# A change to a kernel

A Trainium2 kernel in raw Bass. Each change is traced through the code before it is run; then its result is given, and at the end why.

## The inputs

From the reference program:

~~~python
D_MODEL = 1024
BATCH = 1
SEQ = 512
DEPTH = 2
D_MIX = 1024
MLA_HEADS = 8
QK_NOPE = 64
QK_ROPE = 32
QK_HEAD = QK_NOPE + QK_ROPE
V_HEAD = 64
Q_LORA = 384
KV_LORA = 256
MLA_WIDTH = MLA_HEADS * V_HEAD
ROPE_THETA = 10000.0
Q_BLOCK = 128
POOL_WINDOWS = (2, 4, 8, 16)
POOL_GROUPS = len(POOL_WINDOWS)
POOL_WIDTH = D_MIX - MLA_WIDTH
POOL_GROUP_DIM = POOL_WIDTH // POOL_GROUPS
D_IN = Q_LORA + KV_LORA + QK_ROPE + POOL_WIDTH
D_FF = 2816
EPS = 1e-6
kernel_name = "hybrid_mla_pool_macaron_encoder"
_drawn_inputs = setup_inputs
def setup_inputs(seed: int = 0) -> dict:
    key = jax.random.key(seed)
    ks = jax.random.split(key, 20)
    f32 = jnp.float32
    def w(k, shape, fan_in):
        return jax.random.normal(k, shape, f32) * (fan_in ** -0.5)
    def gain(k, shape):
        return 1.0 + 0.02 * jax.random.normal(k, shape, f32)
    return {
        "x": jax.random.normal(ks[0], (BATCH, SEQ, D_MODEL), f32),
        "ffn1_norm": gain(ks[1], (DEPTH, D_MODEL)),
        "ffn1_w_gu": w(ks[2], (DEPTH, D_MODEL, 2 * D_FF), D_MODEL),
        "ffn1_w_down": w(ks[3], (DEPTH, D_FF, D_MODEL), D_FF),
        "mix_norm": gain(ks[4], (DEPTH, D_MODEL)),
        "w_in": w(ks[5], (DEPTH, D_MODEL, D_IN), D_MODEL),
        "q_lat_norm": gain(ks[6], (DEPTH, Q_LORA)),
        "kv_lat_norm": gain(ks[7], (DEPTH, KV_LORA)),
        "w_uq": w(ks[8], (DEPTH, Q_LORA, MLA_HEADS * QK_HEAD), Q_LORA),
        "w_uk": w(ks[9], (DEPTH, KV_LORA, MLA_HEADS * QK_NOPE), KV_LORA),
        "w_uv": w(ks[10], (DEPTH, KV_LORA, MLA_HEADS * V_HEAD), KV_LORA),
        "q_norm": gain(ks[11], (DEPTH, QK_HEAD)),
        "k_norm": gain(ks[12], (DEPTH, QK_HEAD)),
        "w_pool": w(ks[13], (DEPTH, POOL_GROUPS, POOL_GROUP_DIM, POOL_GROUP_DIM), POOL_GROUP_DIM),
        "pool_scale": gain(ks[14], (DEPTH, POOL_WIDTH)),
        "w_out": w(ks[15], (DEPTH, D_MIX, D_MODEL), D_MIX),
        "ffn2_norm": gain(ks[16], (DEPTH, D_MODEL)),
        "ffn2_w_gu": w(ks[17], (DEPTH, D_MODEL, 2 * D_FF), D_MODEL),
        "ffn2_w_down": w(ks[18], (DEPTH, D_FF, D_MODEL), D_FF),
    }
def setup_inputs(seed=0):
    import zlib
    import numpy as np
    out = dict(_drawn_inputs(seed))
    spreads = {}
    factors = {'ffn1_norm': 4.879,
     'mix_norm': 3.926,
     'q_lat_norm': 8.0,
     'kv_lat_norm': 8.0,
     'q_norm': 8.0,
     'k_norm': 8.0,
     'pool_scale': 4.023,
     'ffn2_norm': 6.246}
    for name, (base, spread) in spreads.items():
        noise = np.random.default_rng([zlib.crc32(name.encode()), seed]).standard_normal(out[name].shape)
        drawn = base * np.exp(spread * noise) if base else spread * noise
        out[name] = __import__('jax').numpy.asarray(drawn.astype(out[name].dtype))
    for name, factor in factors.items():
        out[name] = (out[name] * factor).astype(out[name].dtype)
    return out
~~~

## The kernel

This version passes the check below. Parts that the changes do not touch are left out, as marked.

~~~python
from contextlib import ExitStack
import concourse.bass as bass
from concourse import mybir
F32 = mybir.dt.float32
F32R = mybir.dt.float32r
ACT = mybir.ActivationFunctionType
ALU = mybir.AluOpType
AX_X = mybir.AxisListType.X
P = 128
EPS = 1e-6
QK_NOPE, QK_ROPE, V_HEAD = 64, 32, 64
QK = QK_NOPE + QK_ROPE
PAD = 8
RING = 2
BANKS = 4
def build_trunk(nc, x_in, ffn1_norm, ffn1_w_gu, ffn1_w_down, mix_norm, w_in, q_lat_norm, kv_lat_norm,
                w_uq, w_uk, w_uv, q_norm, k_norm, w_pool, pool_scale, w_out,
                ffn2_norm, ffn2_w_gu, ffn2_w_down, rope_cos, rope_sin, pool_edge, y_out):
    _, S, D = x_in.shape
    DEPTH = ffn1_w_gu.shape[0]
    F = ffn1_w_down.shape[1]
    QL, KVL = w_uq.shape[1], w_uk.shape[1]
    HEADS = w_uq.shape[2] // QK
    PG = w_pool.shape[1]
    DT, TT, FT = D // P, S // P, F // P
    QT, KT = QL // P, KVL // P
    CAT = HEADS * V_HEAD // P
    O_KV, O_PE, O_POOL = QL, QL + KVL, QL + KVL + QK_ROPE
# ... lines 29 to 32 left out
    FFN_PAIRS = FT + len(CHUNKS) * DT // 2
    MIX_PAIRS, OUT_PAIRS = 8, DT // 2
    MIX_GROUPS = 10 + 4 + 4 + 6 + 4
    PAIR_MIX = FFN_PAIRS
# ... lines 37 to 39 left out
    GROUP_MIX = 2 * FFN_PAIRS
    GROUP_UK = GROUP_MIX + 10
    GROUP_UV, GROUP_UQ, GROUP_POOL = GROUP_UK + 4, GROUP_UK + 8, GROUP_UK + 14
    GROUP_OUT = GROUP_MIX + MIX_GROUPS
    GROUP_FFN2 = GROUP_OUT + 2 * DT
    GROUPS = GROUP_FFN2 + 2 * FFN_PAIRS
    ACT_GROUPS = GROUP_POOL - GROUP_UK
    DVE_GROUPS = GROUPS - ACT_GROUPS
    assert PAIRS % RING == 0 and PAIR_MIX % RING == 0 and PAIR_FFN2 % RING == 0
    assert GROUPS % BANKS == 0 and GROUP_MIX % BANKS == 0 and GROUP_FFN2 % BANKS == 0 and GROUP_OUT % BANKS == 0
    NORMS = 5
    N_FFN1, N_MIX, N_KVL, N_QL, N_FFN2 = range(NORMS)
    V_FFN1, V_MIX, V_FFN2 = 0, DT, 2 * DT
    V_KVL = 3 * DT
    V_QL = V_KVL + KT
    V_PS = V_QL + QT
    V_QN, V_KN, V_QPE, V_KPE = V_PS + PG, V_PS + PG + 1, V_PS + PG + 2, V_PS + PG + 3
    VECS = V_KPE + 1
# ... lines 58 to 61 left out
    with ExitStack() as ctx:
        TB = 4 * S
# ... lines 64 to 67 left out
        def place(name, shape, dt, at=None):
            size = 4
            for n in shape[1:]:
                size *= n
            if at is None:
                at = used[0]
                used[0] += (size + 31) // 32 * 32
                assert used[0] <= arena_bytes, name
            return nc.alloc_sbuf_tensor_at(name, shape, dt, offset=base + at), at
        w_raw = [place(f"w_raw{b}", [P, 2048], F32)[0] for b in range(RING)]
        w_hi = [place(f"w_hi{b}", [P, 2048], F32R)[0] for b in range(RING)]
        w_lo = [place(f"w_lo{b}", [P, 2048], F32R)[0] for b in range(RING)]
# ... lines 80 to 92 stand in the diff
        gate = [place(f"gate{i}", [P, S], F32, at_q + i * TB)[0] for i in range(2)]
        up = [place(f"up{i}", [P, S], F32, at_q + (2 + i) * TB)[0] for i in range(2)]
        silu = [place(f"silu{i}", [P, S], F32, at_q + (4 + i) * TB)[0] for i in range(2)]
        hid = [place(f"hid{i}", [P, S], F32, at_q + (6 + i) * TB)[0] for i in range(2)]
        PW = S + 2 * PAD
        zp, _ = place("zp", [P, PG, PW], F32, at_q)
        win_a, _ = place("win_a", [P, PW], F32, at_q + 4 * 4 * PW)
        win_b, _ = place("win_b", [P, PW], F32, at_q + 5 * 4 * PW)
        win_s, _ = place("win_s", [P, PW], F32, at_q + 6 * 4 * PW)
        assert 7 * 4 * PW <= HEADS * TB
        x_tok, _ = place("x_tok", [P, TT, D], F32, at_k)
        y_tok, _ = place("y_tok", [P, TT, D], F32, at_k)
        prob, at_a = place("prob", [P, 2, TT, S], F32)
        z, _ = place("z", [P, QT + KT, S], F32, at_a)
        q_pe, _ = place("q_pe", [P, 2, S], F32, at_a)
        rot_a, _ = place("rot_a", [P, S], F32, at_a + 2 * TB)
        rot_b, _ = place("rot_b", [P, S], F32, at_a + 3 * TB)
        k_pe, _ = place("k_pe", [P, S], F32, at_a + 5 * TB)
        sumsq_l = [place(f"sumsq_l{i}", [P, S], F32, at_a + (6 + i) * TB)[0] for i in range(2)]
        cos_t, _ = place("cos_t", [P, S], F32)
        sin_t, _ = place("sin_t", [P, S], F32)
        k_rot, _ = place("k_rot", [P, S], F32)
        rstd_x, _ = place("rstd_x", [P, S], F32)
        rstd_l, _ = place("rstd_l", [P, S], F32)
        sumsq_x, _ = place("sumsq_x", [P, S], F32)
        square, _ = place("square", [P, S], F32)
        ones, _ = place("ones", [P, P], F32)
        ident, _ = place("ident", [P, P], F32)
        gain_rows, _ = place("gain_rows", [P, P], F32)
        gains, _ = place("gains", [P, P], F32)
        gains_qk, _ = place("gains_qk", [P, DEPTH], F32)
        edge, _ = place("edge", [P, PG, 2 * PAD], F32)
        eps_t, _ = place("eps_t", [P, 2], F32)
        k_rstd, _ = place("k_rstd", [P, HEADS * TT], F32)
        q_rstd, _ = place("q_rstd", [P, HEADS * TT], F32)
        row_max, _ = place("row_max", [P, 2, TT], F32)
        neg_max, _ = place("neg_max", [P, 2, TT], F32)
        row_sum, _ = place("row_sum", [P, 2, TT], F32)
        row_inv, _ = place("row_inv", [P, 2, TT], F32)
        psum = ctx.enter_context(nc.psum_tensor("psum", [P, 8, S], F32))
        bank = [psum[:, i, :] for i in range(8)]
        SUMS, SPREAD, TRANS, OUT = 4, 5, 4, 7
        def sem(name):
            return ctx.enter_context(nc.semaphore(name))
# ... lines 137 to 140 left out
        raw_loaded = [sem(f"raw_loaded{b}") for b in range(RING)]
        hi_split, lo_split = sem("hi_split"), sem("lo_split")
        acc_done, evac_done, evac_act = sem("acc_done"), sem("evac_done"), sem("evac_act")
        x_done, xg_hi_done, xg_lo_done = sem("x_done"), sem("xg_hi_done"), sem("xg_lo_done")
        pool_step = sem("pool_step")
        sumsq_done, sums_done, rms_done, rstd_done = sem("sumsq_done"), sem("sums_done"), sem("rms_done"), sem("rstd_done")
        silu_done, hid_done, h_hi_done, h_lo_done = sem("silu_done"), sem("hid_done"), sem("h_hi_done"), sem("h_lo_done")
# ... lines 148 to 156 stand in the diff
        inv_done, prob_done, prob_dve, trans_done = sem("inv_done"), sem("prob_done"), sem("prob_dve"), sem("trans_done")
        pt_hi_done, pt_lo_done, pt_used = sem("pt_hi_done"), sem("pt_lo_done"), sem("pt_used")
        o_hi_done, o_lo_done = sem("o_hi_done"), sem("o_lo_done")
        C_TRANS, C_PTLO, C_PTUSED, C_OLO = 2 * TT, 3, TT, 1
        def rows(w):
            return w.rearrange("l (k p) n -> l p k n", p=P)
        def gain(l, c):
            return gains[:, bass.ds(l * VECS + c, 1)]
        def pairs_of(buf, width, blocks=8, at=0):
# ... lines 166 to 177 left out
        def wait_evac(eng, l, g, back=0):
            start, add = (g, 0) if isinstance(g, int) else g
            if GROUP_UK <= start - back < GROUP_POOL:
                eng.wait_ge(evac_act, l * ACT_GROUPS + start - back - GROUP_UK + 1)
            else:
                skipped = ACT_GROUPS if start - back >= GROUP_POOL else 0
                eng.wait_ge(evac_done, l * DVE_GROUPS + (start - back - skipped + 1 + BANKS) + add)
# ... lines 185 to 196 left out
            return out
        def wait_x(eng, l, n, d):
            if n == 0:
                eng.wait_ge(x_done, d + 1)
# ... lines 201 to 207 stand in the diff
            for t in range(TT):
                sp.dma_start(x_tok[:, t, :], x_in[0, t * P:(t + 1) * P, :]).then_inc(x_loaded, 16)
            sp.dma_start(cos_t[:, :], rope_cos).then_inc(const_loaded, 16)
            sp.dma_start(sin_t[:, :], rope_sin).then_inc(const_loaded, 16)
            sp.dma_start(edge[:, :, :].rearrange("p g n -> p (g n)"), pool_edge).then_inc(const_loaded, 16)
            def wait_free(l, p):
                sp.wait_ge(lo_split, l * PAIRS + p + 1)
            def load_columns(l, p, b, w, r0, blocks, col, width=256):
                wait_free(l, p)
                half = blocks // 2
                dst = pairs_of(w_raw[b], width, blocks)
                for k in (half, 0):
                    sp.dma_start(dst[:, k:k + half, :],
                                 rows(w)[l, :, r0 + k:r0 + k + half, col]).then_inc(raw_loaded[b], 16)
            def load_ffn(l, p0, w_gu, w_down):
                for c, n in enumerate(CHUNKS):
# ... lines 224 to 227 left out
                    with sp.Fori(0, DT // 4) as i:
                        for b in range(2):
                            load_columns(l, pc + n + 2 * i + b, b, w_down, f0 // P, n,
                                         bass.ds(512 * i + 256 * b, 256))
            with sp.Fori(0, DEPTH) as l:
# ... lines 233 to 245 stand in the diff
                    sp.dma_start(w_raw[p % RING][:, at:at + 1024].rearrange("p (k n) -> p k n", k=KT),
                                 rows(w)[l]).then_inc(raw_loaded[p % RING], 16)
                p += 1
                wait_free(l, p)
                for k in range(2):
                    sp.dma_start(w_raw[p % RING][:, 1024 * k:1024 * k + HEADS * QK],
                                 rows(w_uq)[l, :, k, :]).then_inc(raw_loaded[p % RING], 16)
# ... lines 253 to 257 left out
                for n in range(OUT_PAIRS):
                    r0, c0 = (CAT, 0)[n // 2], 512 * (n % 2)
# ... lines 260 to 266 left out
        def _(act):
# ... lines 268 to 289 left out
            def split_hi_at(l, p):
                split_hi(l, p % RING, 32 * (p // RING + 1), used_at(p - RING) if p >= RING else None, p)
            def rms(l, n, dst, width):
                act.wait_ge(sums_done, l * NORMS + n + 1)
                nc.scalar.activation(dst[:, :], bank[SUMS][:, :], ACT.Sqrt, bias=eps_t[:, 0:1],
                                     scale=1.0 / width).then_inc(rms_done, 1)
# ... lines 296 to 334 left out
                gain_x(0, 0, V_FFN1, d)
            with act.Fori(0, DEPTH) as l:
                for p in range(RING):
                    split_hi_at(l, p)
# ... lines 339 to 354 stand in the diff
                    act.wait_ge(acc_done, l * GROUPS + g + 1)
                    for dst, rows_ in parts:
# ... lines 357 to 406 stand in the diff
                        last = nc.scalar.activation(h_hi[0:QK, o + s:o + s + 1, :], src[0:QK, ix, :], ACT.Copy)
                    last.then_inc(qk_hi, 1)
                def exponent(h, s, t):
                    act.wait_ge(trans_done, l * 32 + 4 * h + 4)
                    act.wait_ge(neg_done, l * 16 + 2 * h + t // 2 + 1)
                    col = bass.ds(4 * h + t, 1)
                    nc.scalar.activation(prob[:, s, t, :], bank[t][:, :], ACT.Exp, bias=neg_max[:, s, t:t + 1],
                                         scale=q_rstd[:, col], accum_out=row_sum[:, s, t:t + 1]).then_inc(exp_done, 1)
# ... lines 415 to 421 left out
                def head_pair(hp, last):
                    for s in range(2):
# ... lines 424 to 440 left out
                        nc.scalar.activation(xg_hi[64 * s:64 * s + 64, bass.ds(CAT + hp, 1), :],
                                             bank[OUT][64 * s:64 * s + 64, :].rearrange("p (o s) -> p o s", o=1),
                                             ACT.Copy).then_inc(o_hi_done, 1)
                act.wait_ge(q_filled, l * HEADS + HEADS)
                for h in range(2):
# ... lines 446 to 451 stand in the diff
                for t in range(TT):
                    exponent(0, 0, t)
                with act.Fori(0, HEADS // 2 - 1) as hp:
                    head_pair(hp, False)
# ... lines 456 to 466 left out
        def _(pe):
# ... lines 468 to 481 left out
            def mm3(out, whi, wlo, xhi, xlo, first, last):
                nc.tensor.matmul(out, whi, xhi, start=first, stop=False)
                nc.tensor.matmul(out, whi, xlo, start=False, stop=False)
                return nc.tensor.matmul(out, wlo, xhi, start=False, stop=last)
            def wait_pair(l, p):
                pe.wait_ge(lo_split, l * PAIRS + p + 1 + RING)
            def wait_bank(l, g):
                wait_evac(pe, l, g, BANKS)
            def sums(l, n, src):
                pe.wait_ge(sumsq_done, l * NORMS + n + 1)
                if n == N_QL:
                    pe.wait_ge(rms_done, l * NORMS + n)
                nc.tensor.matmul(bank[SUMS][:, :], ones[:, :], src[:, :], start=True, stop=True).then_inc(sums_done, 1)
# ... lines 495 to 531 left out
                                            range(n), wait_h if b + j == 0 else nothing, blocks=n)
            with pe.Fori(0, DEPTH) as l:
                ffn(l, 0, 0, 0, N_FFN1, 0)
                g = GROUP_MIX
# ... lines 536 to 550 stand in the diff
                pe.wait_ge(lat_lo, l * (QT + KT) + KT)
                for r in range(4):
                    wait_bank(l, GROUP_UK + r)
                    for k in range(KT):
                        c0 = 512 * k + P * r
# ... lines 556 to 561 stand in the diff
                        c_hi, c_lo = (h[:, k, t * P:(t + 1) * P] for h in (h_hi, h_lo))
# ... lines 563 to 614 stand in the diff
                    p = PAIR_OUT + 2 * half + d // 4
                    if d % 4 == 0:
# ... lines 617 to 633 stand in the diff
                    if first:
                        wait_bank(l, GROUP_OUT + DT + t)
                    else:
                        pe.wait_ge(exp_done, l * 32 + 4 * h - 4 + t + 1)
                    mm3(bank[t][:, :], h_hi[0:QK, s, t * P:(t + 1) * P], h_lo[0:QK, s, t * P:(t + 1) * P],
                        h_hi[0:QK, 2 + s, :], h_lo[0:QK, 2 + s, :], True, True).then_inc(scores_done, 1)
# ... lines 640 to 695 left out
        def _(dve):
# ... lines 697 to 721 left out
            def split_lo(l, p, b):
                dve.wait_ge(hi_split, l * PAIRS + p + 1 + RING)
                for (src, dst), (_, hi) in zip(split_parts(p, w_raw[b], w_lo[b]), split_parts(p, w_raw[b], w_hi[b])):
                    last = V.tensor_tensor(dst, src, hi.bitcast(F32), ALU.subtract)
                last.then_inc(lo_split, 1)
            def split_lo_at(l, p):
                split_lo(l, p, p % RING)
# ... lines 729 to 733 left out
            def rstd(l, n, dst):
                dve.wait_ge(rms_done, l * NORMS + n + 1)
                V.reciprocal(dst[:, :], dst[:, :]).then_inc(rstd_done, 1)
            def wait_rstd(l, n):
                dve.wait_ge(rstd_done, l * NORMS + n + 1)
# ... lines 739 to 788 left out
            with dve.Fori(0, DEPTH) as l:
# ... lines 790 to 797 left out
                rstd(l, N_MIX, rstd_x)
                wait_rstd(l, N_MIX)
                M = GROUP_MIX
                ALL = slice(0, P)
# ... lines 802 to 835 stand in the diff
                    link(V.stream_shuffle(tmp, scaled, swap))
# ... lines 837 to 886 stand in the diff
                    dve.wait_ge(scores_done, l * 32 + 4 * h + t + n)
                    V.reduce_max(row_max[:, s, t:t + n], psum[:, t:t + n, :], AX_X).then_inc(max_done, 1)
                def negate(h, s, i):
                    dve.wait_ge(max_done, l * 24 + 3 * h + (1, 3)[i])
                    V.scalar_tensor_tensor(out=neg_max[:, s, 2 * i:2 * i + 2], in0=row_max[:, s, 2 * i:2 * i + 2], scalar=-1.0,
                                           in1=q_rstd[:, bass.ds(4 * h + 2 * i, 2)], op0=ALU.mult,
                                           op1=ALU.mult).then_inc(neg_done, 1)
# ... lines 894 to 954 left out
        def _(pool):
            G = nc.gpsimd
# ... lines 957 to 965 left out
            def sum_squares(l, tiles, total, wait, base):
                for n, t in enumerate(tiles):
                    wait(n)
                    sq = G.tensor_tensor(total[:, :] if n == 0 else square[:, :], t, t, ALU.mult)
                    if n:
                        link(l, sq, base)
                        last = G.tensor_tensor(total[:, :], total[:, :], square[:, :], ALU.add)
                        if n < len(tiles) - 1:
                            link(l, last, base)
                    else:
                        first = sq
                        link(l, first, base)
                last.then_inc(sumsq_done, 1)
# ... lines 979 to 982 left out
            B = 1 + step[0]
            assert step[0] == X_LINKS
            step[0] = 0
            with pool.Fori(0, DEPTH) as l:
# ... lines 987 to 996 stand in the diff
                        lo, hi = a + s0, b - s1
                        final = n == g
                        dst = win_s if final else (win_a, win_b)[n % 2]
                        if final and g >= 1:
                            pool.wait_ge(mixed_done, l * PG + g)
                        src0 = src[:, lo - s0:hi - s0]
                        src1 = src[:, lo + s1:hi + s1]
                        link(l, G.tensor_tensor(dst[:, lo:hi], src0, src1, ALU.add), B)
                        src, a, b = dst, lo, hi
# ... lines 1006 to 1020 stand in the diff
                    for src, o in ((q_all, 0), (k_all, 2)):
                        last = G.tensor_tensor(h_lo[0:QK, o + s:o + s + 1, :], src[0:QK, ix, :],
                                               h_hi[0:QK, o + s:o + s + 1, :].bitcast(F32), ALU.subtract)
# ... lines 1024 to 1088 left out
~~~

## The check

Each version is built for the chip and then run in the instruction-level simulator with its race detector on. The run must end, and the outputs must be finite and agree with the reference within bounds. A version can fail by a data race, a semaphore race, a deadlock, NaN or inf, wrong values, a read of memory that it has not written, or a refusal by the build. The simulator fills memory that was never written with NaN and refuses most reads of bytes that still belong to an earlier tile. The race detector takes semaphore waits and drains, with what follows from them, as order. Queue order serves between TensorE's matmuls and transposes, except in the row-tile case below; on another engine it does not order a compute instruction's write after an earlier compute instruction's read, whatever the distance. It also counts as data races, when nothing orders them, two engines on one PSUM bank and 32-partition quadrant, reads included; two matmuls from different row tiles of one tiling mode into one bank and quadrant; and two Pool instructions in which different Q7 cores both read or both write the same 16 partitions, the cores being counted from each operand's start partition. A wait on an engine's compute instruction covers its earlier compute instructions. Most reads of SBUF or PSUM bytes last written under another tensor's name are refused, padding included.

## Change 1, to the kernel above

~~~diff
--- before.py
+++ after.py
@@ -80,13 +80,17 @@
         x, _ = place("x", [P, DT, S], F32)
         xg_hi, at_xg_hi = place("xg_hi", [P, DT, S], F32R)
         xg_lo, at_xg_lo = place("xg_lo", [P, DT, S], F32R)
-        sq_k = [place(f"sq_k{i}", [P, S], F32, at_xg_hi + i * TB)[0] for i in range(2)]
-        sq_q = [place(f"sq_q{i}", [P, S], F32, at_xg_hi + (2 + i) * TB)[0] for i in range(2)]
+        sq_k = [place(f"sq_k{i}", [P, S], F32, at_xg_hi + i * TB)[0] for i in range(4)]
         q_rope, _ = place("q_rope", [P, 2, S], F32, at_xg_lo + 2 * TB)
-        h_hi, _ = place("h_hi", [P, 8, S], F32R)
-        h_lo, _ = place("h_lo", [P, 8, S], F32R)
-        v_hi, _ = place("v_hi", [P, TT, P], F32R)
-        v_lo, _ = place("v_lo", [P, TT, P], F32R)
+        h_hi, at_h_hi = place("h_hi", [P, 8, S], F32R)
+        h_lo, at_h_lo = place("h_lo", [P, 8, S], F32R)
+        sq_q = [place(f"sq_q{i}", [P, S], F32, (at_h_hi, at_h_lo)[i // 4] + (4 + i % 4) * TB)[0] for i in range(HEADS)]
+        v_hi, at_v_hi = place("v_hi", [P, TT, P], F32R)
+        v_lo, at_v_lo = place("v_lo", [P, TT, P], F32R)
+        mix3_hi, _ = place("mix3_hi", [P, S], F32R, at_v_hi)
+        mix3_lo, _ = place("mix3_lo", [P, S], F32R, at_v_lo)
+        mix_hi = [h_hi[:, QT + KT + g, :] for g in range(PG - 1)] + [mix3_hi[:, :]]
+        mix_lo = [h_lo[:, QT + KT + g, :] for g in range(PG - 1)] + [mix3_lo[:, :]]
         q_all, at_q = place("q_all", [P, HEADS, S], F32)
         k_all, at_k = place("k_all", [P, HEADS, S], F32)
         v_all, _ = place("v_all", [P, TT, HEADS * V_HEAD], F32)
@@ -148,9 +152,9 @@
         dve_step = sem("dve_step")
         lat_scaled, lat_hi, lat_lo = sem("lat_scaled"), sem("lat_hi"), sem("lat_lo")
         windowed, mixed_done, mixed_hi, mixed_lo = sem("windowed"), sem("mixed_done"), sem("mixed_hi"), sem("mixed_lo")
-        pooled_hi, pooled_lo = sem("pooled_hi"), sem("pooled_lo")
+        pooled_hi, q_sq_rope = sem("pooled_hi"), sem("q_sq_rope")
         k_rope_done, k_filled, q_rope_done, q_filled = sem("k_rope_done"), sem("k_filled"), sem("q_rope_done"), sem("q_filled")
-        k_sq, q_sq, head_sums, root_done, factor_done = sem("k_sq"), sem("q_sq"), sem("head_sums"), sem("root_done"), sem("factor_done")
+        k_sq, k_sq_rope, q_sq, head_sums, root_done, factor_done = sem("k_sq"), sem("k_sq_rope"), sem("q_sq"), sem("head_sums"), sem("root_done"), sem("factor_done")
         k_spread, k_normed = sem("k_spread"), sem("k_normed")
         qk_hi, qk_lo, v_hi_done, v_lo_done = sem("qk_hi"), sem("qk_lo"), sem("v_hi_done"), sem("v_lo_done")
         scores_done, max_done, neg_done, exp_done = sem("scores_done"), sem("max_done"), sem("neg_done"), sem("exp_done")
@@ -201,7 +205,8 @@
             else:
                 end = (GROUP_MIX, GROUP_FFN2, GROUPS)[n - 1]
                 wait_evac(eng, l, end - DT + d)
-        pooled = [place(f"pooled{i}", [P, S], F32, at_a + (4 + 2 * i) * TB)[0] for i in range(2)]
+        M_POOL, M_PE, M_Q = KT, KT + PG, KT + PG + 1
+        Q_ORDER = (2, 0, 1)
         block = ctx.enter_context(nc.Block())
         @block.sync
         def _(sp):
@@ -233,13 +238,13 @@
                 load_ffn(l, 0, ffn1_w_gu, ffn1_w_down)
                 p = PAIR_MIX
                 load_columns(l, p, p % RING, w_in, 0, DT, slice(O_KV, O_KV + 256))
-                load_columns(l, p + 1, (p + 1) % RING, w_in, 0, DT, slice(0, 256))
-                wait_free(l, p + 2)
-                for at, col, width in ((0, 256, P), (1024, O_PE - QK_NOPE, QK)):
-                    sp.dma_start(w_raw[p % RING][:, at:at + DT * width].rearrange("p (k n) -> p k n", k=DT),
-                                 rows(w_in)[l, :, :, col:col + width]).then_inc(raw_loaded[p % RING], 16)
-                load_columns(l, p + 3, (p + 3) % RING, w_in, 0, DT, slice(O_POOL, O_POOL + 256))
-                load_columns(l, p + 4, p % RING, w_in, 0, DT, slice(O_POOL + 256, O_POOL + 512))
+                load_columns(l, p + 1, (p + 1) % RING, w_in, 0, DT, slice(O_POOL, O_POOL + 256))
+                load_columns(l, p + 2, p % RING, w_in, 0, DT, slice(O_POOL + 256, O_POOL + 512))
+                wait_free(l, p + 3)
+                for at, col, width in ((0, O_PE - QK_NOPE, QK), (1024, 256, P)):
+                    sp.dma_start(w_raw[(p + 3) % RING][:, at:at + DT * width].rearrange("p (k n) -> p k n", k=DT),
+                                 rows(w_in)[l, :, :, col:col + width]).then_inc(raw_loaded[(p + 3) % RING], 16)
+                load_columns(l, p + 4, p % RING, w_in, 0, DT, slice(0, 256))
                 p += 5
                 wait_free(l, p)
                 for at, w in ((0, w_uk), (1024, w_uv)):
@@ -339,16 +344,25 @@
                 ffn(l, 0, 0, 0, N_FFN1, 1, V_MIX, False)
                 rms(l, N_MIX, rstd_x, D)
                 split_hi_at(l, PAIR_MIX + 2)
-                def latent_hi(n, t0, width):
-                    for t in range(t0, t0 + width):
-                        act.wait_ge(lat_scaled, l * (QT + KT) + t + 1)
+                def latent_hi(n, tiles):
+                    for i, t in enumerate(tiles):
+                        act.wait_ge(lat_scaled, l * (QT + KT) + (0 if n == N_KVL else KT) + i + 1)
                         nc.scalar.activation(h_hi[:, t, :], z[:, t, :], ACT.Copy, scale=gain(l, V_KVL + t)).then_inc(lat_hi, 1)
                 rms(l, N_KVL, rstd_l, KVL)
-                latent_hi(N_KVL, 0, KT)
-                for p in (PAIR_MIX + 3, PAIR_MIX + 4):
-                    split_hi_at(l, p)
-                rms(l, N_QL, rstd_l, QL)
-                latent_hi(N_QL, KT, QT)
+                latent_hi(N_KVL, range(KT))
+                split_hi_at(l, PAIR_MIX + 3)
+                def mixed(g):
+                    act.wait_ge(mixed_done, l * PG + g + 1)
+                    nc.scalar.activation(mix_hi[g], zp[:, g, PAD:PAD + S], ACT.Copy).then_inc(mixed_hi, 1)
+                mixed(0)
+                split_hi_at(l, PAIR_MIX + 4)
+                mixed(1)
+                mixed(2)
+                act.wait_ge(k_rope_done, l + 1)
+                nc.scalar.activation(k_all[QK_NOPE:QK, :, :],
+                                     k_rot[QK_NOPE:QK, :].rearrange("p (o s) -> p o s", o=1).to_broadcast([QK_ROPE, HEADS, S]),
+                                     ACT.Copy).then_inc(k_filled, 1)
+                mixed(3)
                 for p in (PAIR_MIX + 5, PAIR_MIX + 6):
                     split_hi_at(l, p)
                 def take_group(g, *parts):
@@ -357,50 +371,49 @@
                         last = nc.scalar.activation(dst, bank[g % BANKS][rows_, :], ACT.Copy)
                     last.then_inc(evac_act, 1)
                 LOW, HIGH, ALL = slice(0, 64), slice(64, P), slice(0, P)
+                def take_keys(r):
+                    take_group(GROUP_UK + r, (k_all[0:64, 2 * r, :], LOW), (k_all[0:64, 2 * r + 1, :], HIGH))
+                def take_values(t):
+                    take_group(GROUP_UV + t, (v_all[:, t, :], ALL))
                 act.wait_ge(acc_done, l * GROUPS + GROUP_UK)
-                act.wait_ge(k_rope_done, l + 1)
-                for i in range(2):
-                    nc.scalar.activation(sq_k[i][QK_NOPE:QK, :], k_pe[QK_NOPE:QK, :], ACT.Square).then_inc(k_filled, 1)
+                for i in range(4):
+                    nc.scalar.activation(sq_k[i][QK_NOPE:QK, :], k_pe[QK_NOPE:QK, :], ACT.Square).then_inc(k_sq_rope, 1)
+                    if i % 2:
+                        take_keys(i // 2)
+                rms(l, N_QL, rstd_l, QL)
+                take_keys(2)
+                take_keys(3)
+                take_values(0)
+                latent_hi(N_QL, [KT + t for t in Q_ORDER])
+                for t in range(1, TT):
+                    take_values(t)
+                split_hi_at(l, PAIR_MIX + 7)
+                act.wait_ge(mixed_lo, l * PG + PG)
+                for r in range(2):
+                    take_group(GROUP_UQ + r, (q_pe[:, r, :], ALL))
                 for r in range(4):
-                    take_group(GROUP_UK + r, (k_all[0:64, 2 * r, :], LOW), (k_all[0:64, 2 * r + 1, :], HIGH))
-                for t in range(TT):
-                    take_group(GROUP_UV + t, (v_all[:, t, :], ALL))
-                split_hi_at(l, PAIR_MIX + 7)
-                nc.scalar.activation(k_all[QK_NOPE:QK, :, :],
-                                     k_rot[QK_NOPE:QK, :].rearrange("p (o s) -> p o s", o=1).to_broadcast([QK_ROPE, HEADS, S]),
-                                     ACT.Copy).then_inc(k_filled, 1)
-                for g in range(PG):
-                    act.wait_ge(mixed_done, l * PG + g + 1)
-                    nc.scalar.activation(xg_hi[:, CAT + g, :], zp[:, g, PAD:PAD + S], ACT.Copy).then_inc(mixed_hi, 1)
-                act.wait_ge(mixed_lo, l * PG + PG)
-                for r in range(4):
-                    take_group(GROUP_UQ + r, (q_all[0:64, 2 * r, :], LOW), (q_all[0:64, 2 * r + 1, :], HIGH))
-                for r in range(2):
-                    take_group(GROUP_UQ + 4 + r, (q_pe[:, r, :], ALL))
+                    take_group(GROUP_UQ + 2 + r, (q_all[0:64, 2 * r, :], LOW), (q_all[0:64, 2 * r + 1, :], HIGH))
                 split_hi_at(l, PAIR_MIX + 8)
                 def head_root(n, dst, eps, scale):
                     act.wait_ge(head_sums, l * 2 * HEADS + (n + 1) * HEADS)
                     nc.scalar.activation(dst[:, :], bank[SUMS][:, n * 32:n * 32 + 32], ACT.Sqrt,
                                          bias=eps_t[:, eps:eps + 1], scale=scale).then_inc(root_done, 1)
+                for g in range(PG):
+                    act.wait_ge(acc_done, l * GROUPS + GROUP_POOL + g + 1)
+                    nc.scalar.activation(xg_hi[:, CAT + g, :], bank[(GROUP_POOL + g) % BANKS][:, :], ACT.Copy,
+                                         scale=gain(l, V_PS + g)).then_inc(pooled_hi, 1)
+                split_hi_at(l, PAIR_MIX + 9)
                 head_root(0, k_rstd, 0, 1.0 / QK)
-                for g in range(PG):
-                    wait_evac(act, l, GROUP_POOL + g)
-                    nc.scalar.activation(xg_hi[:, CAT + g, :], pooled[g % 2][:, :], ACT.Copy).then_inc(pooled_hi, 1)
                 act.wait_ge(evac_act, l * ACT_GROUPS + ACT_GROUPS)
                 for h in range(HEADS):
                     j = h % 4
-                    if h >= 2:
-                        act.wait_ge(head_sums, l * 2 * HEADS + HEADS + h - 1)
-                    nc.scalar.activation(sq_q[h % 2][0:QK_NOPE, :], q_all[0:QK_NOPE, h, :], ACT.Square)
-                    nc.scalar.activation(sq_q[h % 2][QK_NOPE:QK, :], q_pe[32 * j:32 * j + 32, h // 4, :],
-                                         ACT.Square).then_inc(q_sq, 1)
-                split_hi_at(l, PAIR_MIX + 9)
+                    nc.scalar.activation(sq_q[h][QK_NOPE:QK, :], q_pe[32 * j:32 * j + 32, h // 4, :],
+                                         ACT.Square).then_inc(q_sq_rope, 1)
                 act.wait_ge(q_rope_done, 2 * l + 2)
-                for h in range(HEADS):
-                    j = h % 4
-                    nc.scalar.activation(q_all[QK_NOPE:QK, h, :], q_rope[32 * j:32 * j + 32, h // 4, :],
-                                         ACT.Copy).then_inc(q_filled, 1)
-                head_root(1, q_rstd, 1, 1.0)
+                for j in range(4):
+                    for h in (j, j + 4):
+                        nc.scalar.activation(q_all[QK_NOPE:QK, h, :], q_rope[32 * j:32 * j + 32, h // 4, :],
+                                             ACT.Copy).then_inc(q_filled, 1)
                 def split_qk(h, s):
                     ix = slice(h, h + 1) if isinstance(h, int) else bass.ds(h, 1)
                     for src, o in ((q_all, 0), (k_all, 2)):
@@ -446,6 +459,7 @@
                     act.wait_ge(k_normed, l * HEADS + h + 1)
                     split_qk(h, h)
                 split_hi_at(l, PAIR_MIX + 10)
+                head_root(1, q_rstd, 1, 1.0)
                 split_hi_at(l, PAIR_MIX + 11)
                 act.wait_ge(k_normed, l * HEADS + HEADS)
                 act.wait_ge(factor_done, 2 * l + 2)
@@ -536,15 +550,13 @@
                 for p in range(5):
                     wait_pair(l, PAIR_MIX + p)
                     for j in range(2):
-                        c0, width, at, cols = (P * j, 256, 0, P) if p != 2 else (0, (P, QK)[j], 1024 * j, (P, QK)[j])
+                        c0, width, at, cols = (P * j, 256, 0, P) if p != 3 else (0, (QK, P)[j], 1024 * j, (QK, P)[j])
                         column_tile(l, g, g % BANKS, (PAIR_MIX + p) % RING, c0, width, xg_hi, xg_lo, range(DT),
                                     wait_xg(l, 1) if g == GROUP_MIX else nothing, cols=cols, at=at)
                         if g == GROUP_MIX:
                             sums(l, N_MIX, sumsq_x)
                         if g == GROUP_MIX + 3:
                             sums(l, N_KVL, sumsq_l[0])
-                        if g == GROUP_MIX + 6:
-                            sums(l, N_QL, sumsq_l[1])
                         g += 1
                 b = (PAIR_MIX + 5) % RING
                 wait_pair(l, PAIR_MIX + 5)
@@ -556,6 +568,8 @@
                         last = mm3(bank[(GROUP_UK + r) % BANKS][:, :], w_hi[b][:, c0:c0 + P], w_lo[b][:, c0:c0 + P],
                                    h_hi[:, k, :], h_lo[:, k, :], k == 0, k == KT - 1)
                     last.then_inc(acc_done, 1)
+                    if r == 2:
+                        sums(l, N_QL, sumsq_l[1])
                 for t in range(TT):
                     wait_bank(l, GROUP_UV + t)
                     for k in range(KT):
@@ -563,52 +577,48 @@
                         wv_hi, wv_lo = (w[b][:, 1024 + 512 * k:1536 + 512 * k] for w in (w_hi, w_lo))
                         last = mm3(bank[(GROUP_UV + t) % BANKS][:, :], c_hi, c_lo, wv_hi, wv_lo, k == 0, k == KT - 1)
                     last.then_inc(acc_done, 1)
+                def head_sum(n, h):
+                    for squares in ((k_sq, k_sq_rope), (q_sq, q_sq_rope))[n]:
+                        pe.wait_ge(squares, l * HEADS + h + 1 if squares is not k_sq_rope else 4 * l + 4)
+                    sq = sq_q[h] if n else sq_k[h % 4]
+                    for t in range(TT):
+                        col = n * 32 + h * TT + t
+                        last = nc.tensor.matmul(bank[SUMS][:, col:col + 1], sq[0:QK, t * P:(t + 1) * P],
+                                                ones[0:QK, 0:1], start=True, stop=True)
+                    last.then_inc(head_sums, 1)
+                pe.wait_ge(rms_done, l * NORMS + N_QL + 1)
+                for h in range(4):
+                    head_sum(0, h)
                 b0, b1 = (PAIR_MIX + 6) % RING, (PAIR_MIX + 7) % RING
                 def uq(k, r):
-                    bb, c0 = (b0, 1024 * k) if k < 2 else (b1, 0)
-                    return [w[bb][:, c0 + P * r:c0 + P * r + P] for w in (w_hi, w_lo)]
+                    b, c0 = (b0, 1024 * k) if k < 2 else (b1, 0)
+                    c0 += (4, 5, 0, 1, 2, 3)[r] * P
+                    if k == 0:
+                        wait_bank(l, GROUP_UQ + r)
+                    last = mm3(bank[(GROUP_UQ + r) % BANKS][:, :], w_hi[b][:, c0:c0 + P], w_lo[b][:, c0:c0 + P],
+                               h_hi[:, KT + k, :], h_lo[:, KT + k, :], k == 0, k == QT - 1)
+                    if k == QT - 1:
+                        last.then_inc(acc_done, 1)
                 wait_pair(l, PAIR_MIX + 6)
                 pe.wait_ge(lat_lo, l * (QT + KT) + QT + KT)
                 for k in range(QT):
                     if k == 2:
                         wait_pair(l, PAIR_MIX + 7)
                     for r in range(4):
-                        if k == 0:
-                            wait_bank(l, GROUP_UQ + r)
-                        last = mm3(bank[(GROUP_UQ + r) % BANKS][:, :], *uq(k, r), h_hi[:, KT + k, :], h_lo[:, KT + k, :],
-                                   k == 0, k == QT - 1)
-                        if k == QT - 1:
-                            last.then_inc(acc_done, 1)
+                        uq(k, r)
                 for r in (4, 5):
-                    wait_bank(l, GROUP_UQ + r)
                     for k in range(QT):
-                        last = mm3(bank[(GROUP_UQ + r) % BANKS][:, :], *uq(k, r), h_hi[:, KT + k, :], h_lo[:, KT + k, :],
-                                   k == 0, k == QT - 1)
-                    last.then_inc(acc_done, 1)
-                def head_sum(n, h):
-                    if n == 0:
-                        pe.wait_ge(k_sq, l * HEADS + h + 1)
-                        pe.wait_ge(k_filled, 3 * l + 2)
-                    else:
-                        pe.wait_ge(q_sq, l * HEADS + h + 1)
-                    sq = (sq_k, sq_q)[n]
-                    for t in range(TT):
-                        col = n * 32 + h * TT + t
-                        last = nc.tensor.matmul(bank[SUMS][:, col:col + 1], sq[h % 2][0:QK, t * P:(t + 1) * P],
-                                                ones[0:QK, 0:1], start=True, stop=True)
-                    last.then_inc(head_sums, 1)
-                for h in range(HEADS):
-                    head_sum(0, h)
+                        uq(k, r)
                 for g in range(PG):
                     wait_bank(l, GROUP_POOL + g)
                     pe.wait_ge(mixed_lo, l * PG + g + 1)
                     c0 = 1024 + P * g
                     mm3(bank[(GROUP_POOL + g) % BANKS][:, :], w_hi[b1][:, c0:c0 + P], w_lo[b1][:, c0:c0 + P],
-                        xg_hi[:, CAT + g, :], xg_lo[:, CAT + g, :], True, True).then_inc(acc_done, 1)
-                for h in range(HEADS):
-                    head_sum(1, h)
+                        mix_hi[g], mix_lo[g], True, True).then_inc(acc_done, 1)
+                for h in range(4, HEADS):
+                    head_sum(0, h)
                 def wait_pooled(k):
-                    pe.wait_ge(pooled_lo, l * PG + k - CAT + 1)
+                    wait_evac(pe, l, GROUP_POOL + k - CAT)
                 def wait_attended(k):
                     pe.wait_ge(o_lo_done, l * HEADS + 2 * (k - CAT) + 2 + C_OLO)
                 def project(half, d, ready):
@@ -617,17 +627,23 @@
                         wait_pair(l, p)
                     column_tile(l, GROUP_OUT + DT * half + d, d % BANKS, p % RING, P * (d % 4), 512, xg_hi, xg_lo,
                                 range(CAT, DT), ready if d == 0 else nothing, blocks=4)
-                for d in range(DT):
-                    project(0, d, wait_pooled)
+                def spread(h):
                     pe.wait_ge(factor_done, 2 * l + 1)
-                    if d >= 2:
-                        pe.wait_ge(k_normed, l * HEADS + d - 1)
+                    if h >= 2:
+                        pe.wait_ge(k_normed, l * HEADS + h - 1)
                     for t in range(TT):
-                        col = d * TT + t
-                        last = nc.tensor.matmul(bank[SPREAD + d % 2][0:QK, t * P:(t + 1) * P],
+                        col = h * TT + t
+                        last = nc.tensor.matmul(bank[SPREAD + h % 2][0:QK, t * P:(t + 1) * P],
                                                 k_rstd[:, col:col + 1].to_broadcast([P, QK]), ident[:, :],
                                                 start=True, stop=True)
                     last.then_inc(k_spread, 1)
+                for d in range(DT):
+                    project(0, d, wait_pooled)
+                    for h in (2 * (d % 4), 2 * (d % 4) + 1):
+                        if d < 4:
+                            spread(h)
+                        else:
+                            head_sum(1, h)
                 def scores(h, s, t, first=False):
                     if t == 0:
                         pe.wait_ge(qk_lo, l * 8 + h + 1)
@@ -802,34 +818,25 @@
                 def scale_group(m, dst, rows_=ALL):
                     wait_group(l, M + m)
                     V.tensor_tensor(dst, bank[(M + m) % BANKS][rows_, :], rstd_x[rows_, :], ALU.mult).then_inc(evac_done, 1)
-                def latent(t0, width):
-                    for t in range(t0, t0 + width):
+                def scale_latents(tiles):
+                    for t in tiles:
                         V.tensor_tensor(z[:, t, :], z[:, t, :], rstd_l[:, :], ALU.mult).then_inc(lat_scaled, 1)
-                    for t in range(t0, t0 + width):
-                        dve.wait_ge(lat_scaled, l * (QT + KT) + t + 1)
-                        dve.wait_ge(lat_hi, l * (QT + KT) + t + 1)
+                def latents_lo(n0, tiles):
+                    for i, t in enumerate(tiles):
+                        dve.wait_ge(lat_scaled, l * (QT + KT) + n0 + i + 1)
+                        dve.wait_ge(lat_hi, l * (QT + KT) + n0 + i + 1)
                         V.scalar_tensor_tensor(out=h_lo[:, t, :], in0=z[:, t, :], scalar=gain(l, V_KVL + t),
                                                in1=h_hi[:, t, :].bitcast(F32), op0=ALU.mult, op1=ALU.subtract).then_inc(lat_lo, 1)
-                for t in range(KT):
-                    scale_group(t, z[:, t, :])
-                split_lo_at(l, PAIR_MIX + 2)
-                scale_group(2, z[:, KT, :])
-                scale_group(3, z[:, KT + 1, :])
-                rstd(l, N_KVL, rstd_l)
-                wait_rstd(l, N_KVL)
-                latent(0, KT)
-                split_lo_at(l, PAIR_MIX + 3)
-                scale_group(4, z[:, KT + 2, :])
-                scale_group(5, k_pe[QK_NOPE:QK, :], slice(QK_NOPE, QK))
-                split_lo_at(l, PAIR_MIX + 4)
-                for side in (slice(0, PAD), slice(PAD + S, PW)):
-                    V.memset(zp[:, :, side], 0.0)
-                scale_group(6, zp[:, 0, PAD:PAD + S])
-                rstd(l, N_QL, rstd_l)
-                wait_rstd(l, N_QL)
-                latent(KT, QT)
-                scale_group(7, zp[:, 1, PAD:PAD + S])
-                split_lo_at(l, PAIR_MIX + 5)
+                def scale_pool(g):
+                    scale_group(M_POOL + g, zp[:, g, PAD:PAD + S])
+                def mix(g):
+                    dve.wait_ge(windowed, l * PG + g + 1)
+                    V.scalar_tensor_tensor(out=zp[:, g, PAD:PAD + S], in0=win_s[:, PAD:PAD + S], scalar=0.5 ** (g + 1),
+                                           in1=zp[:, g, PAD:PAD + S], op0=ALU.mult, op1=ALU.subtract).then_inc(mixed_done, 1)
+                def mix_split(g):
+                    dve.wait_ge(mixed_done, l * PG + g + 1)
+                    dve.wait_ge(mixed_hi, l * PG + g + 1)
+                    V.tensor_tensor(mix_lo[g], zp[:, g, PAD:PAD + S], mix_hi[g].bitcast(F32), ALU.subtract).then_inc(mixed_lo, 1)
                 def rope(dst, src, g, scaled, tmp, rows_):
                     link(V.tensor_scalar(scaled, src, g, None, ALU.mult))
                     V.tensor_tensor(dst, scaled, cos_t[rows_, :], ALU.mult)
@@ -837,50 +844,71 @@
                     link(V.tensor_tensor(tmp, tmp, sin_t[rows_, :], ALU.mult))
                     return V.tensor_tensor(dst, dst, tmp, ALU.add)
                 R = slice(QK_NOPE, QK)
+                for t in range(KT):
+                    scale_group(t, z[:, t, :])
+                split_lo_at(l, PAIR_MIX + 2)
+                for side in (slice(0, PAD), slice(PAD + S, PW)):
+                    V.memset(zp[:, :, side], 0.0)
+                scale_pool(0)
+                scale_pool(1)
+                rstd(l, N_KVL, rstd_l)
+                wait_rstd(l, N_KVL)
+                scale_latents(range(KT))
+                latents_lo(0, range(KT))
+                split_lo_at(l, PAIR_MIX + 3)
+                scale_pool(2)
+                mix(0)
+                scale_pool(3)
+                mix_split(0)
+                split_lo_at(l, PAIR_MIX + 4)
+                mix(1)
+                scale_group(M_PE, k_pe[R, :], R)
+                dve.wait_ge(evac_done, l * DVE_GROUPS + GROUP_MIX + M_PE + 1 + BANKS)
+                rope(k_rot[R, :], k_pe[R, :], gains[R, bass.ds(l * VECS + V_KPE, 1)], k_all[R, 0, :], k_all[R, 1, :], R).then_inc(k_rope_done, 1)
+                mix_split(1)
+                mix(2)
+                scale_group(M_Q, z[:, KT + Q_ORDER[0], :])
+                mix_split(2)
+                mix(3)
+                scale_group(M_Q + 1, z[:, KT + Q_ORDER[1], :])
+                mix_split(3)
+                split_lo_at(l, PAIR_MIX + 5)
+                scale_group(M_Q + 2, z[:, KT + Q_ORDER[2], :])
+                split_lo_at(l, PAIR_MIX + 6)
+                rstd(l, N_QL, rstd_l)
+                wait_rstd(l, N_QL)
+                scale_latents([KT + t for t in Q_ORDER])
+                latents_lo(KT, [KT + t for t in Q_ORDER])
+                split_lo_at(l, PAIR_MIX + 7)
                 dve.wait_ge(lat_lo, l * (QT + KT) + QT + KT)
-                rope(k_rot[R, :], k_pe[R, :], gains[R, bass.ds(l * VECS + V_KPE, 1)], rot_a[R, :], rot_b[R, :], R).then_inc(k_rope_done, 1)
-                scale_group(8, zp[:, 2, PAD:PAD + S])
-                scale_group(9, zp[:, 3, PAD:PAD + S])
-                split_lo_at(l, PAIR_MIX + 6)
-                dve.wait_ge(evac_done, l * DVE_GROUPS + GROUP_UK + BANKS)
-                for g in range(PG):
-                    dve.wait_ge(windowed, l * PG + g + 1)
-                    V.scalar_tensor_tensor(out=zp[:, g, PAD:PAD + S], in0=win_s[:, PAD:PAD + S], scalar=0.5 ** (g + 1),
-                                           in1=zp[:, g, PAD:PAD + S], op0=ALU.mult, op1=ALU.subtract).then_inc(mixed_done, 1)
-                    if g == 0:
-                        split_lo_at(l, PAIR_MIX + 7)
-                for g in range(PG):
-                    dve.wait_ge(mixed_done, l * PG + g + 1)
-                    dve.wait_ge(mixed_hi, l * PG + g + 1)
-                    V.tensor_tensor(xg_lo[:, CAT + g, :], zp[:, g, PAD:PAD + S], xg_hi[:, CAT + g, :].bitcast(F32),
-                                    ALU.subtract).then_inc(mixed_lo, 1)
-                split_lo_at(l, PAIR_MIX + 8)
-                dve.wait_ge(evac_act, l * ACT_GROUPS + ACT_GROUPS)
                 for r in range(2):
+                    wait_evac(dve, l, GROUP_UQ + r)
                     rope(q_rope[:, r, :], q_pe[:, r, :], gain(l, V_QPE), rot_a[:, :], rot_b[:, :], ALL).then_inc(q_rope_done, 1)
                     dve.wait_ge(q_rope_done, 2 * l + r + 1)
+                split_lo_at(l, PAIR_MIX + 8)
                 def head_factor(n, dst):
                     dve.wait_ge(root_done, 2 * l + n + 1)
                     V.reciprocal(dst[:, :], dst[:, :]).then_inc(factor_done, 1)
-                head_factor(0, k_rstd)
                 for g in range(PG):
                     wait_group(l, GROUP_POOL + g)
-                    V.tensor_scalar(pooled[g % 2][:, :], bank[(GROUP_POOL + g) % BANKS][:, :], gain(l, V_PS + g), None,
-                                    ALU.mult).then_inc(evac_done, 1)
-                    wait_evac(dve, l, GROUP_POOL + g)
                     dve.wait_ge(pooled_hi, l * PG + g + 1)
-                    V.tensor_tensor(xg_lo[:, CAT + g, :], pooled[g % 2][:, :], xg_hi[:, CAT + g, :].bitcast(F32),
-                                    ALU.subtract).then_inc(pooled_lo, 1)
-                split_lo_at(l, PAIR_MIX + 9)
-                dve.wait_ge(k_filled, 3 * l + 3)
+                    V.scalar_tensor_tensor(out=xg_lo[:, CAT + g, :], in0=bank[(GROUP_POOL + g) % BANKS][:, :],
+                                           scalar=gain(l, V_PS + g), in1=xg_hi[:, CAT + g, :].bitcast(F32),
+                                           op0=ALU.mult, op1=ALU.subtract).then_inc(evac_done, 1)
+                head_factor(0, k_rstd)
+                dve.wait_ge(k_filled, l + 1)
                 for d in range(DT):
                     add_to_x(l, GROUP_OUT + d, d % BANKS, d, 1.0)
-                    dve.wait_ge(k_spread, l * HEADS + d + 1)
-                    V.scalar_tensor_tensor(out=k_all[0:QK, d, :], in0=k_all[0:QK, d, :], scalar=gains_qk[0:QK, bass.ds(l, 1)],
-                                           in1=bank[SPREAD + d % 2][0:QK, :], op0=ALU.mult, op1=ALU.mult).then_inc(k_normed, 1)
-                    if d == 1:
-                        head_factor(1, q_rstd)
-                split_lo_at(l, PAIR_MIX + 10)
+                    if d < 4:
+                        for h in (2 * d, 2 * d + 1):
+                            dve.wait_ge(k_spread, l * HEADS + h + 1)
+                            V.scalar_tensor_tensor(out=k_all[0:QK, h, :], in0=k_all[0:QK, h, :], scalar=gains_qk[0:QK, bass.ds(l, 1)],
+                                                   in1=bank[SPREAD + h % 2][0:QK, :], op0=ALU.mult, op1=ALU.mult).then_inc(k_normed, 1)
+                    if d == 0:
+                        split_lo_at(l, PAIR_MIX + 9)
+                    if d == 4:
+                        split_lo_at(l, PAIR_MIX + 10)
+                head_factor(1, q_rstd)
                 split_lo_at(l, PAIR_MIX + 11)
                 dve.wait_ge(factor_done, 2 * l + 2)
                 def maximum(h, s, t, n=1):
@@ -987,10 +1015,8 @@
                 x_squares(l, 1, B)
                 sum_squares(l, [z[:, t, :] for t in range(KT)], sumsq_l[0],
                             lambda t: wait_evac(pool, l, GROUP_MIX + t), B)
-                sum_squares(l, [z[:, KT + t, :] for t in range(QT)], sumsq_l[1],
-                            lambda t: wait_evac(pool, l, GROUP_MIX + KT + t), B)
                 for g in range(PG):
-                    wait_evac(pool, l, GROUP_MIX + 6 + g)
+                    wait_evac(pool, l, GROUP_MIX + M_POOL + g)
                     src, a, b = zp[:, g, :], 0, PW
                     for n in range(g + 1):
                         s0, s1 = (1, 0) if n == 0 else (2 ** (n - 1), 2 ** (n - 1))
@@ -1006,15 +1032,21 @@
                     G.tensor_tensor(win_s[:, PAD:2 * PAD], win_s[:, PAD:2 * PAD], edge[:, g, 0:PAD], ALU.mult)
                     G.tensor_tensor(win_s[:, S:S + PAD], win_s[:, S:S + PAD], edge[:, g, PAD:2 * PAD],
                                     ALU.mult).then_inc(windowed, 1)
+                sum_squares(l, [z[:, KT + t, :] for t in Q_ORDER], sumsq_l[1],
+                            lambda t: wait_evac(pool, l, GROUP_MIX + M_Q + t), B)
                 for h in range(HEADS):
                     if h % 2 == 0:
                         wait_evac(pool, l, GROUP_UK + h // 2)
-                    if h == 0:
-                        pool.wait_ge(k_filled, 3 * l + 2)
-                    if h >= 2:
-                        pool.wait_ge(head_sums, l * 2 * HEADS + h - 1)
-                    G.tensor_tensor(sq_k[h % 2][0:QK_NOPE, :], k_all[0:QK_NOPE, h, :], k_all[0:QK_NOPE, h, :],
+                    if h >= 4:
+                        pool.wait_ge(head_sums, l * 2 * HEADS + h - 3)
+                    G.tensor_tensor(sq_k[h % 4][0:QK_NOPE, :], k_all[0:QK_NOPE, h, :], k_all[0:QK_NOPE, h, :],
                                     ALU.mult).then_inc(k_sq, 1)
+                pool.wait_ge(acc_done, l * GROUPS + GROUP_OUT)
+                for h in range(HEADS):
+                    if h % 2 == 0:
+                        wait_evac(pool, l, GROUP_UQ + 2 + h // 2)
+                    G.tensor_tensor(sq_q[h][0:QK_NOPE, :], q_all[0:QK_NOPE, h, :], q_all[0:QK_NOPE, h, :],
+                                    ALU.mult).then_inc(q_sq, 1)
                 def split_qk(h, s, dyn):
                     ix = bass.ds(h, 1) if dyn else slice(h, h + 1)
                     pool.wait_ge(qk_hi, l * 8 + h + 1)
~~~

### Trace

1. Hunks in order.
   - Allocations: `sq_k` goes from 2 to 4 tiles on `xg_hi` blocks 0-3. `sq_q` becomes 8 tiles on blocks 4-7 of `h_hi` and `h_lo`. `mix_hi/mix_lo` sit on `h_hi/h_lo` blocks 5-7 plus `mix3_*` over `v_hi/v_lo`.
   - Semaphores: `pooled_lo` goes; `q_sq_rope` and `k_sq_rope` arrive.
   - `pooled` goes; `M_POOL=2`, `M_PE=6`, `M_Q=7`, `Q_ORDER=(2,0,1)`.
   - SP: the five `w_in` pairs are reordered.
   - ACT: new order for latents, mixed, keys, values, UQ (rope groups first), pooled and roots.
   - PE: special pair 3, N_QL sums after UK r=2, head sums split up, `mix_hi` operands, spreads two per d.
   - DVE: interleaved scale, mix and rope; k rope scratch in `k_all`; pooled low part straight from PSUM.
   - Pool: windows before the q-latent squares; new q squares.

2. Do weights and groups agree? Pair 0 carries KV (groups 0,1), pair 1 pool 0,1 (2,3), pair 2 pool 2,3 (4,5), pair 3 `QK` columns at 0 and q tile 2 at 1024 (6,7), pair 4 q tiles 0,1 (8,9). PE uses `p != 3 else (0, (QK, P)[j], 1024 * j, ...)`. DVE scales 0,1 to z, 2-5 to zp, 6 to k_pe, and 7,8,9 to `z[KT+2], z[KT], z[KT+1]`. `evac_done` therefore still rises in group order. Each pair keeps two DMAs. Columns 768..1023 of the raw tile keep old weights, written earlier under the same name, and are not multiplied. `split_parts` is left out; whether it treats a pair specially is not visible.

3. UQ columns: `(4, 5, 0, 1, 2, 3)[r] * P` gives rope blocks first, and ACT takes r=0,1 to `q_pe` and r=2..5 to heads. Pool waits on `GROUP_UQ + 2 + h // 2`. Consistent.

4. Does `mix_hi` collide with latents? KT+QT=5, so latents use blocks 0-4 and mix uses 5,6,7. FFN1's matmuls on `h_hi` precede group `GROUP_MIX` on PE, and DVE's zp scaling waits for that group. `mixed_done` hands this on to ACT.
   `mix3_hi` is 2048 bytes, equal to `v_hi`. Its last reader is pool group 3. The v split lines are unseen; the printed route into attention passes `k_normed`, which follows `k_spread`, issued on PE after that matmul.

5. `sq_q[0]` covers `h_hi` block 4 and `sq_q[1..3]` cover mix 0-2; `sq_q[4..7]` lie in `h_lo`. Can a square land before the matmul reads? Pool has `pool.wait_ge(acc_done, l * GROUPS + GROUP_OUT)`. ACT has waited `GROUP_POOL + g + 1` at g=3, the same value. PE itself had waited `mixed_lo` and `lat_lo`, which covers DVE's reads of `mix_hi`. Halves 0:64 (Pool) and 64:96 (ACT) are disjoint, and `head_sum(1, h)` waits for both and reads 0:96 only. `split_qk` writes blocks 0-3, away from these.

6. `sq_k`: ACT waits `acc_done ... GROUP_UK` before the four Squares, so `xg_hi` is finished with. Pool's first write waits evac UK+0, issued after two Squares. For h=4 Pool waits head_sums 16l+1, which is head 0; for h=7 it is 16l+4. PE's order is k 0-3, k 4-7, q 0-7, so the counts name the right sums. The rope half is read with `4 * l + 4`.

7. Bank 4. `sums(N_QL)` writes after `rms_done` of N_KVL. k head sums wait `rms_done ... N_QL + 1`. `head_root(0)` waits all 8, and PE's next write there is `head_sum(1,0)` at d=4, after `spread` waited `factor_done 2l+1`, which implies root_done. `head_root(1)` waits 16; transposes into the same bank need exponents that ACT issues later. Each sum is a lone start/stop matmul, so the cleared `has_written` bits the Trainium skill (PSUM page) describes damage no open group.

8. k rope scratch `k_all[R, 0/1]`: `x_tok` shares those bytes, but its readers are long finished. ACT's broadcast into `k_all[64:96]` waits `k_rope_done`, posted by the last reader of the scratch. k_pe is waited by `evac_done ... M_PE + 1 + BANKS`.

9. zp pads: memset precedes `scale_pool(0)`, whose `evac_done` Pool awaits. `mix(g)` waits windowed g. Pool's final window for g waits mixed_done 4l+g. `q_all` over zp is written after `mixed_lo` 4l+4, which covers DVE, and ACT's own zp reads through `mixed_hi`.

10. z overlaps: `q_pe` covers z[0],z[1]; the KV latent reads on DVE precede the mixed_lo increment ACT waited for. `rot_a/rot_b` cover z[2],z[3]; DVE waited lat_hi and lat_lo. Pool's squares of z precede rms N_QL. Rewriting `rstd_l` on ACT follows its lat_scaled waits for both KV tiles.

11. Pooled: ACT reads the bank after acc_done, DVE after `pooled_hi`, so the two do not collide in one bank. PE's reuse waits DVE's `evac_done`, and `wait_pooled` names the same count. The operand set is one PSUM tensor, one SBUF tensor and a pointer scalar, legal for VectorE, which may take one tensor from PSUM.

12. Spread: h=0,1 after d=0; h=2 waits k_normed 8l+1, so bank 5 has been read; h=7 waits 8l+6. DVE waits `k_filled l+1` and k_spread h+1. Pool's reads of `k_all` precede the head sums.

13. Deadlock, early part. DVE `mix_split(0)` needs ACT `mixed(0)`, after hi split +3, which needs groups 2,3: done. ACT split +4 needs groups 4,5; banks 0,1 were evacuated. DVE rope precedes `mix_split(1)`; ACT's mixed(1), mixed(2) need only `mix(1)`, `mix(2)`. mixed(3) follows k_rope_done, already posted. Splits +5 and +6 need groups 6,7 and 8,9. Group 9 needs bank 1's group 5, evacuated.

14. Deadlock, later part. rms N_QL needs PE past UK r=2, whose bank needs group 8 evacuated. DVE awaits that root only after `split_lo +6`. UV t=0 needs UK+0 taken. PE k sums 0-3 need Pool squares of groups ACT has taken. Split +7 needs UV finished, and ACT takes all four values first. PE d=4 needs lo +9, done by DVE at d=0. DVE's lo +10 at d=4 needs ACT past q_filled and `k_normed` 2, and acc of OUT+3: available. `head_root(1)` needs PE through d=7, which needs Pool/ACT squares and DVE adds. `head_factor(1)` comes after the adds, so no cycle.

15. Pool's `square` reuse: the first op of the QL sum is linked, which covers the KVL add that read `square`. `link` numbering follows emission order. Pool squares start at partition 0 in all operands, so cores match.

16. Weighing: every printed overlap has a wait. The riskiest new access is Pool writing `sq_q` over the mix and latent tiles, closed by the wait on `acc_done` at `GROUP_OUT`. What remains is the unseen `split_parts`, the v split and `used_at`. The forecast is a pass.

Verdict before the run: it passes the check (chance of passing: 83 in 100).

### Result

The version passed the check.

## Why change 1 passed

A near version failed with a data race:

~~~text
RaceCondition: Single-core race (core 0)
WRITE(xg_hi_56) without proper synchronization with prior op WRITE(sq_k0_58) which is Pool instruction #68, but this WRITE is only synchronized with Pool instructions through #67.
Prior Instruction I-8677 :  PL TensorTensor wait:S[head_sums]>=R[Pool_tmp_8674] out=[dt.float32@sq_k0_58_set:[[512, 64], [1, 512]]] in=[dt.float32@k_all_78_set+2048:[[4096, 64], [1, 512]], dt.float32@k_all_78_set+2048:[[4096, 64], [1, 512]]] op=AluOpType.mult  update:S[k_sq]++1
[cut]
~~~

From that version to this one:

~~~diff
--- before.py
+++ after.py
@@ -81,5 +81,5 @@
         xg_hi, at_xg_hi = place("xg_hi", [P, DT, S], F32R)
         xg_lo, at_xg_lo = place("xg_lo", [P, DT, S], F32R)
-        sq_k = [place(f"sq_k{i}", [P, S], F32, at_xg_hi + (4 + i) * TB)[0] for i in range(4)]
+        sq_k = [place(f"sq_k{i}", [P, S], F32, at_xg_hi + i * TB)[0] for i in range(4)]
         q_rope, _ = place("q_rope", [P, 2, S], F32, at_xg_lo + 2 * TB)
         h_hi, at_h_hi = place("h_hi", [P, 8, S], F32R)
~~~

The easiest place to break is where `sq_k` lies inside `xg_hi`. The line that keeps it right is `sq_k = [place(f"sq_k{i}", [P, S], F32, at_xg_hi + i * TB)[0] for i in range(4)]`: blocks 0-3. CAT is 8*64/128 = 4, so ACT's pooled write `xg_hi[:, CAT + g, :]` and the later attention write at `CAT + hp` touch only blocks 4-7.

The near version had `(4 + i) * TB`, which puts `sq_k0` on block 4. The message's Pool instruction reads `k_all` at +2048 = 4*512, so it is h=4, the second use of `sq_k0`. ACT's write for g=0 waits only `acc_done` at `GROUP_POOL + g + 1`. Before that group PE has run `head_sum(0, h)` only for h 0-3. The sums for h 4-7, which await `k_sq` 8l+5 and up, come after the pool matmuls. So ACT's chain reaches Pool only through the square of h=3, "through #67", and #68 is unordered. The message names the tensor `xg_hi` but not the later instruction; ACT's pooled write is likely.

The deciding rule, from the check and the message, is that only semaphore waits and drains, with what follows from them, order two engines. For compute instructions of two engines, disjoint SBUF blocks remove the need for a wait.

On a chip. No chip run of this version is shown, and a pass in the simulator leaves that open.

The trace in hindsight. The outcome was right, but the near fault's place was only half closed. Step 1 had the right placement, "blocks 0-3". Step 6 checked the earlier `xg_hi` readers, the `head_sums` counts and the rope half. It did not set the four tiles against ACT's later pooled writes to blocks 4-7, which no wait orders after head sums 4-7.

Step 16 named `sq_q` as the riskiest access; its wait on `acc_done` at `GROUP_OUT` is sound.



Steps 2, 4 and 16 rested partly on left-out lines: `split_parts`, the v split and `used_at`. The pass settles those doubts for the simulator only.

To carry over. When scratch tiles are placed inside a larger buffer and some of their consumers move later, compare the scratch blocks with every later write to that buffer. Where they overlap, count whether the writer's wait reaches the last scratch write and read, reuses of a slot included.
